# A change to a kernel

A Trainium2 kernel in Tile. Each change is traced through the code before it is run; then its result is given, and at the end why.

## The inputs

From the reference program:

~~~python
D_MODEL = 1024
BATCH = 1
SEQ = 2048
DEPTH = 1
N_META = 16
BLOCK = 128
PAD = BLOCK - N_META
HEAD_DIM = 64
SB_HEADS = 8
SB_WIDTH = SB_HEADS * HEAD_DIM
SWA_Q_HEADS = 16
SWA_KV_HEADS = 2
SWA_GROUP = SWA_Q_HEADS // SWA_KV_HEADS
SWA_WIDTH = SWA_Q_HEADS * HEAD_DIM
SWA_KV_WIDTH = SWA_KV_HEADS * HEAD_DIM
WINDOW = 128
ROPE_THETA = 10000.0
RMS_EPS = 1e-6
SPLITS = (SB_WIDTH, SB_WIDTH, SB_WIDTH, SWA_WIDTH, SWA_KV_WIDTH, SWA_KV_WIDTH, SB_WIDTH, SWA_WIDTH, D_MODEL, D_MODEL)
IN_COLS = sum(SPLITS)
kernel_name = "hybrid_stickbreak_swa_sink_gated"
_drawn_inputs = setup_inputs
def setup_inputs(seed: int = 0) -> dict:
    key = jax.random.key(seed)
    ks = jax.random.split(key, 10)
    f32 = jnp.float32
    x = jax.random.normal(ks[0], (BATCH, SEQ, D_MODEL), f32)
    meta_tokens = jax.random.normal(ks[1], (N_META, D_MODEL), f32)
    norm_gain = 1.0 + 0.02 * jax.random.normal(ks[2], (DEPTH, D_MODEL), f32)
    w_in = jax.random.normal(ks[3], (DEPTH, D_MODEL, IN_COLS), f32) * D_MODEL ** -0.5
    w_branch_sb = jax.random.normal(ks[4], (DEPTH, SB_WIDTH, D_MODEL), f32) * SB_WIDTH ** -0.5
    w_branch_swa = jax.random.normal(ks[5], (DEPTH, SWA_WIDTH, D_MODEL), f32) * SWA_WIDTH ** -0.5
    w_out = jax.random.normal(ks[6], (DEPTH, D_MODEL, D_MODEL), f32) * D_MODEL ** -0.5
    attn_sinks = jax.random.normal(ks[7], (DEPTH, SWA_Q_HEADS), f32)
    final_norm_gain = 1.0 + 0.02 * jax.random.normal(ks[8], (D_MODEL,), f32)
    return {"x": x, "meta_tokens": meta_tokens, "norm_gain": norm_gain, "w_in": w_in,
            "w_branch_sb": w_branch_sb, "w_branch_swa": w_branch_swa, "w_out": w_out,
            "attn_sinks": attn_sinks, "final_norm_gain": final_norm_gain}
def setup_inputs(seed=0):
    import zlib
    import numpy as np
    out = dict(_drawn_inputs(seed))
    spreads = {}
    factors = {'meta_tokens': 4.942, 'norm_gain': 8.0, 'attn_sinks': 8.0, 'final_norm_gain': 3.0}
    for name, (base, spread) in spreads.items():
        noise = np.random.default_rng([zlib.crc32(name.encode()), seed]).standard_normal(out[name].shape)
        drawn = base * np.exp(spread * noise) if base else spread * noise
        out[name] = __import__('jax').numpy.asarray(drawn.astype(out[name].dtype))
    for name, factor in factors.items():
        out[name] = (out[name] * factor).astype(out[name].dtype)
    return out
~~~

## The kernel

This version passes the check below. Parts that the changes do not touch are left out, as marked.

~~~python
from contextlib import ExitStack
import concourse.bass as bass
import concourse.tile as tile
from concourse import mybir
from concourse._compat import with_exitstack
F32 = mybir.dt.float32
F32R = mybir.dt.float32r
I32 = mybir.dt.int32
AF = mybir.ActivationFunctionType
ALU = mybir.AluOpType
AX = mybir.AxisListType
PSUM = bass.MemoryType.PSUM
DRAM = bass.MemoryType.DRAM
P = 128
D = 1024
KT = D // P
SEQ = 2048
NM = 16
GT = 512
RW = GT + NM
NB = SEQ // P
EPS = 1e-6
# ... lines 23 to 30 left out
AB = 6
QW = 6.0
SB = 4
FAST = 16
IDLE = 13
PLAIN = 2
FIRST = (2.0, 3.0)
C_SBQ, C_SBK, C_SBV, C_SWQ, C_SWK, C_SWV, C_SBZ, C_SWZ, C_GSB, C_GSW = (
    0, 512, 1024, 1536, 2560, 2688, 2816, 3328, 4352, 5376)
def f32(ap):
    return ap.bitcast(F32)
@with_exitstack
def tile_kernel(ctx, tc, x, xt, meta, metat, gain, w_in, w_sb, w_sw, w_out, sinks, fgain,
                cost, sint, ident_c, sel_c, out):
    nc = tc.nc
    V, A, G, T = nc.vector, nc.scalar, nc.gpsimd, nc.tensor
    def DMA(dst, src):
        return nc.sync.dma_start(*(t.bitcast(F32) if t.dtype == F32R else t for t in (dst, src)))
    ctx.enter_context(tc.manual_schedule(engines={mybir.EngineType.PE}))
    cp = ctx.enter_context(tc.tile_pool(name="const", bufs=1, side="left"))
    dp = ctx.enter_context(tc.tile_pool(name="dram", bufs=1, space=DRAM))
    pp = ctx.enter_context(tc.tile_pool(name="ps", bufs=1, space=PSUM))
    def ps(tag):
        return pp.tile([P, 512], F32, tag=tag, name="ps_" + tag, bufs={"g": 2, "z": 2, "t": 2, "o": 2}[tag])
# ... lines 55 to 61 left out
    cp.tile([P, 88], F32, name="pad")
# ... lines 63 to 67 left out
    vm = cp.tile([P, 4, 2, P], F32R, name="vm")
    wm = [cp.tile([P, GT], F32R, name=f"wm{i}") for i in range(2)]
# ... lines 70 to 76 left out
    def dram(name, shape, dt=F32):
        return dp.tile(shape, dt, tag=name, name=name)
# ... lines 79 to 102 left out
    def evac_split(h, l, acc, scale=1.0):
        A.activation(h, acc, AF.Copy, scale=scale)
        V.scalar_tensor_tensor(l, acc, scale, f32(h), op0=ALU.mult, op1=ALU.subtract)
    def rsqrt(r, ssq, pool, mid=lambda: None, t=None):
        V.tensor_scalar(ssq, ssq, 1.0 / D, EPS, op0=ALU.mult, op1=ALU.add)
        A.activation(r, ssq, AF.Ln)
        A.activation(r, r, AF.Exp, scale=-0.5)
# ... lines 110 to 112 left out
        V.tensor_tensor(t, r, r, op=ALU.mult)
        V.tensor_tensor(t, t, ssq, op=ALU.mult)
        V.tensor_scalar(t, t, -0.5, 1.5, op0=ALU.mult, op1=ALU.add)
        V.tensor_tensor(r, r, t, op=ALU.mult)
    clock = [0.0]
    def weave(main, side, ratio, credit=0.0):
# ... lines 119 to 140 left out
        for _ in chain(*gens):
            pass
    wp = ctx.enter_context(tc.tile_pool(name="w", bufs=1, side="right"))
# ... lines 144 to 146 left out
        raw = wp.tile([P, KT, P], F32, tag="raw", name="raw", bufs=2)[:, :w.shape[2], :]
# ... lines 148 to 153 left out
        wh, wl = (wp.tile([P, KT, P], F32R, tag=t, name=t, bufs=3)[:, :n, :] for t in ("wh", "wl"))
        key = w.name, c0
        if key in kept:
# ... lines 157 to 159 left out
        raw = load(c0, w) if raw is None else raw
# ... lines 161 to 184 left out
        V.tensor_tensor(a, a, b, op=ALU.mult)
        h, l = ring(), ring()
        A.copy(h, a)
        V.tensor_tensor(l, a, f32(h), op=ALU.subtract)
# ... lines 189 to 194 left out
        V.tensor_tensor(t, h, l, op=ALU.mult)
        h, l = h.bitcast(F32R), l.bitcast(F32R)
        A.copy(h, t)
        V.tensor_tensor(l, t, f32(h), op=ALU.subtract)
# ... lines 199 to 201 left out
        V.tensor_tensor(l, t, f32(h), op=ALU.subtract)
    def slots(tiles):
        it = iter(tiles)
        return lambda: next(it)
    def columns(t):
        return t.rearrange("p a b c -> p (a b c)")
# ... lines 208 to 212 left out
        for name, kk, g in (("b11", k, ga), ("b21", k + HK, ga), ("t1", k, gb), ("b22", k + HK, gb)):
# ... lines 214 to 216 left out
        b11, b21, b12, b22 = (stg() for _ in names)
# ... lines 218 to 223 left out
        t3 = free()
        V.tensor_tensor(t3, b22, b12, op=ALU.subtract)
        V.tensor_tensor(b12, b12, b11, op=ALU.subtract)
        part_split(*blk["t1", k], b12)
        part_split(*blk["b22", k], b22)
        V.tensor_tensor(b22, b22, b12, op=ALU.subtract)
        V.tensor_tensor(b21, b21, b22, op=ALU.subtract)
# ... lines 231 to 239 left out
        w = [wp.tile([P, KT, P], F32R, tag=t, name=t, bufs=3) for t in ("wh", "wl")]
        parts = [[t[:, i * HK:(i + 1) * HK] for t in w] for i in range(2)]
        for (h, l), src in zip(parts, srcs):
            A.copy(h, src)
        for (h, l), src in zip(parts, srcs):
# ... lines 245 to 253 left out
        V.tensor_tensor(r, low[0], low[1], op=ALU.add)
        V.tensor_tensor(q, r, one[0], op=ALU.subtract)
        yield
        w = fill(r, q)
        V.tensor_tensor(q, one[1], q, op=ALU.subtract)
        V.tensor_tensor(r, one[0], low[0], op=ALU.subtract)
# ... lines 260 to 263 left out
        V.tensor_tensor(r, low2[0], low2[1], op=ALU.add)
        V.tensor_tensor(q, r, two[0], op=ALU.subtract)
        yield
        w = fill(r, low[1])
        V.tensor_tensor(r, two[1], q, op=ALU.subtract)
        yield w
        w = fill(q, r)
        V.tensor_tensor(q, two[0], low2[0], op=ALU.subtract)
        yield w
        yield fill(q, low2[1])
    def branch_by_pairs(groups, blk, ahead, part, bank, new, gate_of, before, during, early):
        ga, gb = groups
        n, m = iter(range(14)), iter(range(14))
        def product(acc, w, name, start=False, stop=False):
            wh, wl = w
            for k in range(HK):
                h, l = blk[name, k]
                T.matmul(acc, lhsT=wh[:, k, :], rhs=h, start=start and k == 0, stop=False, skip_group_check=True)
                T.matmul(acc, lhsT=wh[:, k, :], rhs=l, start=False, stop=False, skip_group_check=True)
                T.matmul(acc, lhsT=wl[:, k, :], rhs=h, start=False, stop=stop and k == HK - 1, skip_group_check=True)
# ... lines 284 to 291 left out
        def close(d, z, w):
            gt = gate_of(d, ga)
            product(z, w, "t4", stop=True)
            t = part[d, ga] = new(d, ga)
            V.tensor_tensor(t, z, gt, op=ALU.mult)
# ... lines 297 to 301 left out
        rest = lambda: None
        for c in (0, 4):
# ... lines 304 to 345 left out
            if early:
                product(zb, ahead[0][0], "t2")
                keep(b, gb, zb)
            close(a + 1, za, w[1])
            w = step()
            if not early:
                product(zb, w[0], "t2")
                keep(b, gb, zb)
            middle()
            product(x, w[1], "b22", stop=True)
            gated_sum(b, gb, x)
            w = step()
            product(zb, w[0], "t3")
            gated_sum(b + 1, gb, zb)
# ... lines 360 to 366 stand in the diff
        def bank():
            return ps("gzt"[next(banks) % 3])
        def ringr(dt=F32R):
            return cp.tile([P, GT], dt, tag="R", name="ringr", bufs=29)
        def small(tag, bufs):
            return cp.tile([P, GT], F32, tag=tag, name=tag, bufs=bufs)
        for tag, shape, n in (("ssq", [P, 2, 2], 4), ("rs", [P, 2], 4), ("nwt", [P, 4], 2)):
            for _ in range(n):
                cp.tile(shape, F32, tag=tag, name=tag, bufs=n)
        fg = cp.tile([P, D], F32, name="fg")
# ... lines 377 to 389 left out
        def raw_tile():
            return cp.tile([P, D], F32, tag="xr", name="res", bufs=3)
# ... lines 392 to 397 left out
        def next_half(ga, gb):
# ... lines 399 to 475 left out
            raws = [quarters(load(d * P, w_sw)) for d in (0, 2)]
# ... lines 477 to 496 left out
            low.extend(squarish(small("a", AB)) for _ in range(2))
            for i, t in enumerate(low):
                DMA(t, w_sw[1][:, i * HK:(i + 1) * HK])
            yield
            next(gen[0])
            yield
            with tc.issue_after(last_x[0]):
                for name in ("t2", "b22"):
                    for k in range(HK):
                        fetch((name, k), ringr)
            yield
            late_splits(*(("t2", k) for k in range(HK)))
# ... lines 509 to 514 stand in the diff
        for half, groups in enumerate(halves):
            part, merged, wo = {}, {}, {}
# ... lines 517 to 523 stand in the diff
                if later is None:
                    low_part()
                else:
                    later.append(low_part)
            osb = {}
            ga, gb = groups
            gates = [(d + c, g) for c in (0, 4) for d, g in
                     ((0, ga), (2, ga), (0, gb), (1, gb), (1, ga), (2, gb), (3, gb), (3, ga))]
            loaded_gates = []
            def more_gates(n):
                while len(loaded_gates) < n and gates:
                    d, g = gates.pop(0)
                    gt = small("gt", 3)
                    DMA(gt, gw[d][g])
                    loaded_gates.append(((d, g), gt))
            def gate_of(d, g):
                more_gates(3)
                key, gt = loaded_gates.pop(0)
# ... lines 542 to 611 left out
            first_of, after = [], []
            second = [None]
            def during(n):
# ... lines 615 to 618 left out
                if n in (1, 2, 3):
                    keys = sorted(away)
                    if half:
                        keys = [(t, k) for t in ("t3", "t4") for k in range(HK)]
                    a, b = ((0, 3, 5, 7), (0, 2, 4, 8))[half][n - 1:n + 1]
                    late_splits(*keys[a:b])
                elif n in (4, 5, 6, 7 + half):
                    other_branch((4, 5, 6, 7 + half).index(n), groups[0], ringr)
                elif n in (9, 11, 12, 13):
                    other_branch((9, 11, 12, 13).index(n), groups[1], ringl)
            in_r = {(d, ga) for d in ((0, 2, 3, 4, 6), (0, 2, 3))[half]} | {(2, gb)}
            new = lambda d, g: (ringr if (d, g) in in_r else ringl)(F32)
            if half == 0:
                hand.enter_context(tc.manual_schedule(engines={mybir.EngineType.Activation, mybir.EngineType.DVE}))
            rest = [branch_by_pairs(groups, blk, ahead, part, bank, new, gate_of, before, during, half == 1)]
# ... lines 634 to 643 stand in the diff
                project(acc, ws_of[d], [osb[k, g] for k in range(4)])
                for f in rest:
                    f()
                rest = []
                gt = small("gt", 3)
                loaded[0] = DMA(gt, gs[d][g]).ins
# ... lines 650 to 666 stand in the diff
                    pair = cp.tile([P, 2, 2], F32, tag="ssq", name="ssq2", bufs=4)
                    def normed(*ts, g=g, t0=t0, pair=pair, res=res):
                        a = ts[0] - t0
                        sums = pair[:, a:a + len(ts), 0]
                        V.tensor_tensor(sums, sums, pair[:, a:a + len(ts), 1], op=ALU.add)
                        rs = cp.tile([P, 2], F32, tag="rs", name="rs2", bufs=4)[:, :len(ts)]
                        rsqrt(rs, sums, cp)
                        for n, t in enumerate(ts):
                            row = g * GT + t * P
                            for ch in range(2):
# ... lines 677 to 684 stand in the diff
                        cs = slice(ch * GT, (ch + 1) * GT)
                        row = g * GT + t * P
                        if ch == 0:
# ... lines 688 to 751 stand in the diff
    xh, xl = {}, {}
    for tag, shape, n in (("ssq", [P, 2, 4], 3), ("rs", [P, 4], 2), ("rs8", [P, 8], 1), ("nwt", [P, 4], 2)):
        for _ in range(n):
            tp.tile(shape, F32, tag=tag, name=tag, bufs=n)
    def tmp(dt=F32, rows=P):
        return tp.tile([rows, GT], dt, tag="tmp", name="tmp", bufs=9)
    def ring_x(dt=F32):
        return tp.tile([P, GT], dt, tag="xs", name="xs", bufs=XS)
    def sums():
        return tp.tile([P, 2, 4], F32, tag="ssq", name="ssq", bufs=3)
    def squares(src, rows, n):
        ssq = sums()
# ... lines 764 to 769 left out
    def scales(ssq, rows, n, tag="rs", mid=lambda: None):
        V.tensor_tensor(ssq[:rows, 0, :n], ssq[:rows, 0, :n], ssq[:rows, 1, :n], op=ALU.add)
        rs = tp.tile([P, 4], F32, tag=tag, name="rs", bufs=2)
# ... lines 773 to 775 left out
        acc = ps("t")
# ... lines 777 to 779 left out
    def scale_rows(rs, rb=None):
# ... lines 781 to 784 left out
    def x_tiles(key, n):
        xh[key] = xp.tile([P, KT, GT], F32R, tag=f"xh{n}", name="xh")
        xl[key] = xp.tile([P, KT, GT], F32R, tag=f"xl{n}", name="xl")
# ... lines 788 to 803 left out
        rows = spread(rs, NM, 1)
        V.tensor_tensor(t, t, gn.unsqueeze(2).to_broadcast([P, KT, NM]), op=ALU.mult)
        V.tensor_tensor(t, t, rows.unsqueeze(1).to_broadcast([P, KT, NM]), op=ALU.mult)
# ... lines 807 to 809 left out
    def gemm(acc, w, g, more=False, low_last=False):
        wh, wl = w
# ... lines 812 to 829 left out
    def meta_cols(ms, bank="o"):
# ... lines 831 to 833 left out
    def col_tile(w, g, use, first=False, bank="g", mbank="o"):
        acc = ps(bank)
# ... lines 836 to 881 left out
        V.tensor_tensor(lv, mv, f32(hv), op=ALU.subtract)
    pending, soon, late = [], [], []
    def flush(queue):
        todo = queue[:]
# ... lines 886 to 946 left out
    def tiles_by_tile(makes, groups, meta=False, bank="g"):
# ... lines 948 to 960 left out
    waiting = []
# ... lines 962 to 969 left out
        kk = sp.tile([P, 4, 9 * P], F32R, name="kk")
# ... lines 971 to 1210 left out
            r = bp.tile([P, RW], F32, tag="row", name="row", bufs=12)
# ... lines 1212 to 1234 left out
            wh = bp.tile([P, GT], F32R, tag="wh", name="wth", bufs=3)
            wl = bp.tile([P, GT], F32R, tag="wl", name="wtl", bufs=3)
# ... lines 1237 to 1294 left out
    HK = KT // 2
# ... lines 1296 to 1302 left out
        V.tensor_tensor(t, h0, h1, op=ALU.subtract)
        V.tensor_tensor(e, l0, l1, op=ALU.subtract)
        V.tensor_tensor(t, t, e, op=ALU.add)
# ... lines 1306 to 1310 left out
        t2, t3, t4 = [tuple(pool.tile([P, HK, GT], F32R, tag=f"{n}{s}", name=f"{n}{s}") for s in "hl")
                      for n in ("t2", "t3", "t4")]
        t1 = (xh[gb], xl[gb])
# ... lines 1314 to 1337 left out
    def combined_anew(ga, gb, rs, pool, short):
        ts = [tuple(pool.tile([P, HK, GT], F32R, tag=f"{n}{s}", name=f"{n}{s}") for s in "hl")
              for n in ("t1", "t2", "t3", "t4")]
        put_by = []
        def steps():
# ... lines 1343 to 1348 left out
            for k in range(KT):
                one = normal(gb, k, bs[k], rb)
                next(one)
                drain(last)
# ... lines 1353 to 1355 left out
            drain(last)
# ... lines 1357 to 1389 left out
    def pair_weights(c, d, pool, out, begin=False):
        raws, whole = [], []
# ... lines 1392 to 1395 left out
        a11, a12, a21, a22 = (r[:, j:j + HK, :] for r in raws for j in (0, HK))
        r1, r2, r3, r4 = (tmp().rearrange("p (k c) -> p k c", k=HK) for _ in range(4))
        s2, s1, s3, s4 = ([pool.tile([P, HK, P], F32R, tag="s" + i, name="s" + i, bufs=SB) for i in "hl"] for _ in range(4))
        V.tensor_tensor(r1, a21, a22, op=ALU.add)
        V.tensor_tensor(r2, r1, a11, op=ALU.subtract)
# ... lines 1401 to 1403 left out
        V.tensor_tensor(r3, a11, a21, op=ALU.subtract)
# ... lines 1405 to 1408 left out
        V.tensor_tensor(r4, a12, r2, op=ALU.subtract)
# ... lines 1410 to 1417 left out
        out.extend([(h1[:, :HK, :], l1[:, :HK, :]), (h1[:, HK:, :], l1[:, HK:, :]), (h2[:, HK:, :], l2[:, HK:, :]),
                    s1, s2, s3, s4])
    def sums_ahead(gs_, rs, short):
        ssqs = [sums() for _ in gs_]
        todo = [(g, ssq, i, f) for g, ssq in zip(gs_, ssqs) for i in range(4) for f in range(2)]
        while todo:
            for g, ssq, i, f in todo[:4]:
                t = ring_x()
                DMA(t, x[g * GT + i * P:g * GT + (i + 1) * P, f * GT:(f + 1) * GT])
                A.activation(t, t, AF.Square, accum_out=ssq[:, f, i:i + 1])
            del todo[:4]
            yield
        t, u = (short()[:, :8] for _ in range(2))
# ... lines 1431 to 1436 stand in the diff
        b22 = xh[gb][:, HK:, :], xl[gb][:, HK:, :]
        banks = iter(range(1 << 30))
        def product(a, b):
            acc = ps("gzt"[next(banks) % 3])
            (wh, wl), (h, l) = a, b
            for k in range(HK):
                T.matmul(acc, lhsT=wh[:, k, :], rhs=h[:, k, :], start=k == 0, stop=False)
                T.matmul(acc, lhsT=wh[:, k, :], rhs=l[:, k, :], start=False, stop=False)
                T.matmul(acc, lhsT=wl[:, k, :], rhs=h[:, k, :], start=False, stop=k == HK - 1)
            return acc
        def add(t, acc, u):
            V.tensor_tensor(t, acc, u, op=ALU.add)
        def gate_out(dst, t, silu):
# ... lines 1450 to 1456 left out
        for n, ((_, cdst, csilu), (_, ddst, dsilu)) in enumerate(pairs):
            a11, a12, a22, s1, s2, s3, s4 = nxt
            end = n + 1 == len(pairs)
            if n and not end:
                nxt = []
                drain(pair_weights(pairs[n + 1][0][0], pairs[n + 1][1][0], pool, nxt))
# ... lines 1463 to 1467 left out
            if not n:
                nxt = []
                ordered()
                drain(pair_weights(pairs[1][0][0], pairs[1][1][0], pool, nxt))
# ... lines 1472 to 1491 left out
    halves = ([2, 3], [0, 1])
    g0, g1 = halves[0]
    hand = ExitStack()
    hand.enter_context(tc.manual_schedule(engines={mybir.EngineType.DVE}))
    queue = ExitStack()
    queue.enter_context(tc.manual_schedule(engines={mybir.EngineType.SP}))
    with (tc.tile_pool(name="start", bufs=1, side="left") as bp,
          tc.manual_schedule(engines={mybir.EngineType.Activation})):
        hsplit[0] = vsplit[0] = True
        raws, accs, ms = [], {}, [None] * 3
# ... lines 1502 to 1511 left out
        def square(t, ssq, i, f=0):
            A.activation(t, t, AF.Square, accum_out=ssq[:, f, i:i + 1])
        def products(g, n, tag):
            accs[g, n] = ps(tag)
            drain(gemm(accs[g, n], ts[n][0], ("u", g), low_last=(g, n) == (g0, 0)))
# ... lines 1517 to 1544 left out
        raw = wp.tile([P, KT, P], F32, tag="raw", name="raw", bufs=2)
        raws.extend(bp.tile([P, GT], F32, tag="raw0", name="raw0", bufs=KT) for k in range(KT))
# ... lines 1547 to 1550 left out
        ts = [sbt[0]()]
# ... lines 1552 to 1574 left out
        rs = scales(ssq0, P, 4)
# ... lines 1576 to 1583 left out
        todo = blocks(g1)
# ... lines 1585 to 1616 left out
        raw = load(C_SWQ)
        pair = wp.tile([P, KT, P], F32, tag="raw", name="raw", bufs=2).rearrange("p k c -> p (k c)")
# ... lines 1619 to 1639 left out
    held = pending[:]
    del pending[:]
    for half, groups in enumerate(halves):
        gts = [lambda spec=spec: gate(*spec) for spec in specs[half]]
        if half == 1:
            with tc.tile_pool(name="fast1", bufs=1, side="left") as bp:
                byhand, hand = ExitStack(), ExitStack()
# ... lines 1647 to 1649 left out
                ts = [mk() for mk in sbt[:3]]
                *sums_x, late_lows, side = combined_anew(*groups, rs1, bp, short)
                pairs = list(zip(swz[::2], swz[1::2]))
                nxt = []
                first_pair = pair_weights(pairs[0][0][0], pairs[0][1][0], bp, nxt, True)
                side = chain(mixed(side, first_pair, (6, 7, 9)), first_pair)
                next(side)
                ts.append(gts.pop(0)())
                many = iter((1, 2, 1, 2, 2, 2, 1, 2))
                banks = iter("gzgzgzgz")
                for tiles in (ts[:3], ts[3:]):
                    for g in groups:
                        for w, use, _ in tiles:
                            drain(lagged(col_tile(w, g, use, bank=next(banks))))
                            for _ in range(next(many)):
                                next(side, None)
                drain(side)
                def rest():
                    for h, l, t in late_lows:
# ... lines 1669 to 1675 stand in the diff
            begun = []
            few = 2 if m else 3
            vsplit[0] = True
            sw_k, sw_v, sw_q, attend, ending, sel = window(half, groups, sp)
            if m:
                late_consts(sel)
                for j, t in put_off:
                    DMA(j, t)
                put_off = None
                queue.close()
            q = [[lambda p=p: sw_q(p) for p in (2 * s, 2 * s + 1)] for s in range(4)]
            steps = [(s, g) for s in range(4) for g in groups]
            if m:
                (wk, use_k, _), (wv, use_v, _), (wq, use_q, _) = sw_k(), sw_v(), sw_q(0)
                hold[0] = True
                drain(col_tile(wk, g0, use_k), col_tile(wv, g0, use_v), col_tile(wq, g0, use_q, bank="z"))
# ... lines 1692 to 1708 left out
            else:
                for mk, gs_ in ((sw_k, groups), (sw_v, groups), *((f, groups[:1]) for f in q[0])):
                    w, use, _ = mk()
                    for g in gs_:
                        drain(lagged(col_tile(w, g, use, bank=("g", "z")[len(begun) % 2])))
# ... lines 1714 to 1721 left out
            drain(side)
# ... lines 1723 to 1728 left out
        with tc.tile_pool(name=f"sb{half}", bufs=1, side="left") as bp:
# ... lines 1730 to 1739 left out
            drain(side)
        if half == 0:
            with tc.tile_pool(name="fast", bufs=1, side="left") as bp:
# ... lines 1743 to 1746 left out
                with tc.manual_schedule(engines={mybir.EngineType.Activation}):
# ... lines 1748 to 1760 left out
                    drain(sums_x[4])
# ... lines 1762 to 1767 left out
        else:
            ringl = rings()
            blk, away = {}, {}
            def pieces():
                made = [ringl(F32) for _ in range(43)]
                ring = slots([*(t.bitcast(F32R) for t in made[4:]), wm[0], wm[1], columns(vm[:, 0:2])])
# ... lines 1774 to 1778 left out
                for k in range(HK):
# ... lines 1780 to 1785 left out
                    if k == 3:
                        raws = [quarters(load(d * P, w_sw)) for d in (0, 2)]
# ... lines 1788 to 1796 left out
            blocks, ahead = [], []
            side = pieces()
            byhand = ExitStack()
            byhand.enter_context(tc.manual_schedule(engines={mybir.EngineType.Activation, mybir.EngineType.DVE}))
            next(side)
            made_w = [gts[rest]()]
            for mk in (*gts[rest + 1:], None):
                if mk:
                    made_w.append(mk())
                w, use, _ = made_w.pop(0)
                for g in groups:
                    drain(lagged(col_tile(w, g, use)))
                    next(side)
# ... lines 1810 to 1816 stand in the diff
    import numpy as np
    import concourse.bacc as bacc
    from concourse.bass_utils import run_bass_kernel_spmd
    a = {k: np.asarray(v) for k, v in inputs.items()}
    half = 32
    inv = np.power(10000.0, (-np.arange(half, dtype=np.float32) / np.float32(half)).astype(np.float64)).astype(np.float32)
    pos = np.arange(SEQ + NM - 1, -1, -1, dtype=np.float32)
    ang = (pos[None, :] * inv[:, None]).astype(np.float64)
    sin = np.sin(ang).astype(np.float32)
# ... lines 1826 to 1854 left out
~~~

## The check

Each version is built for the chip and then run in the instruction-level simulator with its race detector on. The run must end, and the outputs must be finite and agree with the reference within bounds. A version can fail by a data race, a semaphore race, a deadlock, NaN or inf, wrong values, a read of memory that it has not written, or a refusal by the build. The simulator fills memory that was never written with NaN and refuses most reads of bytes that still belong to an earlier tile. Tile gives a tile its slot at its first write; tiles of one tag take their slots in the order in which the code first writes them, while other ready work may be reordered; a deadlock over slots is found when the kernel is built.

## Change 1, to the kernel above

~~~diff
--- before.py
+++ after.py
@@ -360,7 +360,7 @@
             middle()
             rest = lambda d=b + 1, z=zb, w=w[1]: close(d, z, w)
         return rest
-    def finish(ringl, blk, away, blocks, ahead):
+    def finish(ringl, blk, away, blocks, ahead, out_sums):
         cp = cst.enter_context(tc.tile_pool(name="wb", bufs=1, side="right"))
         banks = iter(range(1 << 30))
         loaded = [None]
@@ -509,6 +509,205 @@
             late_splits(*(("b22", k) for k in range(2)))
             yield
             yield
+        def by_quads(ga, gb, raws, a11, a12, a22, b11, b21, res, gone):
+            places = {}
+            def lend(*tiles):
+                return iter([t for pair in tiles for t in pair])
+            def fetched(name, it, src):
+                places[name] = [(next(it), next(it)) for _ in range(HK)]
+                for (h, l), s in zip(places[name], src):
+                    DMA(f32(l), s)
+            def own(name, it):
+                places[name] = [(next(it), next(it)) for _ in range(HK)]
+            def weight_sums(name):
+                return [out_sums[name, k] for k in range(HK)]
+            c11, c12, c21, c22 = ([raws[d, g] for d in ds] for ds, g in (
+                (range(HK), ga), (range(HK, KT), ga), (range(HK), gb), (range(HK, KT), gb)))
+            osb_tiles, extra = lend(*gone), []
+            for tag in ("wh", "wl"):
+                for _ in range(3):
+                    u = columns2(wp.tile([P, KT, P], F32R, tag=tag, name=tag, bufs=3))
+                    extra.extend((u[:, :GT], u[:, GT:]))
+            extra = iter(extra)
+            own("s1", osb_tiles)
+            fetched("t1", osb_tiles, weight_sums("t1"))
+            own("s2", extra)
+            def summed(dst, a, b, op, key=None):
+                def f():
+                    V.tensor_tensor(dst, a, b, op=op)
+                    if key:
+                        name, k = key
+                        A.copy(places[name][k][0], dst)
+                return f
+            def low_of(name, k, src, copies=None):
+                def f():
+                    h, l = places[name][k]
+                    V.tensor_tensor(l, src, f32(h), op=ALU.subtract)
+                    if copies:
+                        high(copies, k)
+                return f
+            def high(name, k):
+                h, l = places[name][k]
+                A.copy(h, f32(l))
+            def low_there(name, k, copies=None):
+                def f():
+                    h, l = places[name][k]
+                    V.tensor_tensor(l, f32(l), f32(h), op=ALU.subtract)
+                    if copies:
+                        high(copies, k)
+                return f
+            ks = range(HK)
+            todo = [summed(c22[k], c21[k], c22[k], ALU.add, ("s1", k)) for k in ks]
+            todo += [low_of("s1", k, c22[k], "t1") for k in ks]
+            todo += [summed(c21[k], c11[k], c21[k], ALU.subtract) for k in ks]
+            todo += [low_there("t1", k) for k in ks]
+            todo += [summed(c11[k], c22[k], c11[k], ALU.subtract, ("s2", k)) for k in ks]
+            todo += [low_of("s2", k, c11[k], "t2") for k in ks]
+            todo += [low_there("t2", k) for k in ks]
+            todo += [summed(c12[k], c12[k], c11[k], ALU.subtract, ("s4", k)) for k in ks]
+            todo += [low_of("s4", k, c12[k], "b22") for k in ks]
+            todo += [low_there("b22", k) for k in ks]
+            def s3_high(k):
+                A.copy(places["s3"][k][0], c21[k])
+            def s3_low(k):
+                def f():
+                    if k == 0:
+                        for j in ks:
+                            s3_high(j)
+                    low_of("s3", k, c21[k], "t3")()
+                return f
+            todo += [s3_low(k) for k in ks]
+            todo += [low_there("t3", k, "t4") for k in ks]
+            todo += [low_there("t4", k) for k in ks]
+            def work(n=3):
+                for f in todo[:n]:
+                    f()
+                del todo[:n]
+            zs_ = [ps("o"), ps("t"), ps("o"), ps("t")]
+            xs_ = [ps("g"), ps("z"), ps("g"), ps("z")]
+            def product(acc, a, b, t, start=False, stop=False, c=slice(0, GT)):
+                ts = slice(t * P, (t + 1) * P)
+                for k in range(HK):
+                    (ah, al), (bh, bl) = a[k], b[k]
+                    T.matmul(acc[:, c], lhsT=ah[:, ts], rhs=bh[:, c], start=start and k == 0, stop=False, skip_group_check=True)
+                    T.matmul(acc[:, c], lhsT=ah[:, ts], rhs=bl[:, c], start=False, stop=False, skip_group_check=True)
+                    T.matmul(acc[:, c], lhsT=al[:, ts], rhs=bh[:, c], start=False, stop=stop and k == HK - 1, skip_group_check=True)
+            def add(g, t, ch, acc):
+                r = res[g, t][ch]
+                V.tensor_tensor(r, acc, r, op=ALU.add)
+                return r
+            ssq = {}
+            def square(g, t, ch, acc):
+                if (g, t) not in ssq:
+                    ssq[g, t] = cp.tile([P, 2, 2], F32, tag="ssq", name="ssq2", bufs=4)[:, 0]
+                A.activation(acc, res[g, t][ch], AF.Square, accum_out=ssq[g, t][:, ch:ch + 1])
+            def norm(g, t):
+                sq = ssq[g, t]
+                q = cp.tile([P, 2], F32, tag="rs", name="rs2", bufs=4)
+                r, u = q[:, :1], q[:, 1:]
+                V.tensor_tensor(sq[:, :1], sq[:, :1], sq[:, 1:], op=ALU.add)
+                V.tensor_scalar(sq[:, :1], sq[:, :1], 1.0 / D, EPS, op0=ALU.mult, op1=ALU.add)
+                A.activation(r, sq[:, :1], AF.Ln)
+                A.activation(r, r, AF.Exp, scale=-0.5)
+                yield
+                V.scalar_tensor_tensor(u, r, r, sq[:, :1], op0=ALU.mult, op1=ALU.mult)
+                V.tensor_scalar(u, u, -0.5, 1.5, op0=ALU.mult, op1=ALU.add)
+                V.tensor_tensor(r, r, u, op=ALU.mult)
+                for ch in range(2):
+                    c = res[g, t][ch]
+                    V.scalar_tensor_tensor(c, c, r, fg[:, ch * GT:(ch + 1) * GT], op0=ALU.mult, op1=ALU.mult)
+                    row = g * GT + t * P
+                    DMA(out[row:row + P, ch * GT:(ch + 1) * GT], c)
+                yield
+            rows = range(4)
+            for t in rows:
+                product(xs_[t], a12, b21, t, True, True)
+                add(ga, t, 0, xs_[t])
+                work()
+            again = lend(*a12, *b21)
+            fetched("t2", again, weight_sums("t2"))
+            fetched("b22", again, [w_out[0, k * P:(k + 1) * P, GT:] for k in range(HK, KT)])
+            for t in rows:
+                product(zs_[t], a11, b11, t, True)
+                add(ga, t, 0, zs_[t])
+                work()
+            for t in rows:
+                square(ga, t, 0, xs_[t])
+            again = lend(*a11, *b11)
+            own("s4", again)
+            fetched("t3", again, weight_sums("t3"))
+            for t in rows:
+                product(xs_[t], places["s1"], places["t1"], t, True)
+                add(gb, t, 1, xs_[t])
+                work()
+            own("s3", lend(*places["s1"]))
+            fetched("t4", lend(*places["t1"]), weight_sums("t4"))
+            for t in rows:
+                product(zs_[t], places["s2"], places["t2"], t)
+                add(ga, t, 1, zs_[t])
+                work()
+            for t in rows:
+                product(xs_[t], places["s4"], places["b22"], t, stop=True)
+                add(ga, t, 1, xs_[t])
+                square(ga, t, 1, xs_[t])
+                work()
+            lag = []
+            for t in rows:
+                product(zs_[t], places["s3"], places["t3"], t)
+                add(gb, t, 1, zs_[t])
+                square(gb, t, 1, xs_[t])
+                work()
+                for n in lag:
+                    next(n)
+                lag = [norm(ga, t)]
+                next(lag[0])
+            t = 3
+            rf = small("gt", 3), small("gt", 3)
+            s0 = cp.tile([P, 2], F32, tag="rs", name="rs2", bufs=4)[:, :1]
+            V.tensor_scalar(s0, ssq[gb, t][:, 1:], 1.0 / D, EPS, op0=ALU.mult, op1=ALU.add)
+            V.tensor_tensor(rf[1], res[gb, t][1], fg[:, GT:], op=ALU.mult)
+            for t in rows[:3]:
+                product(zs_[t], a22, places["t4"], t, stop=True)
+                add(gb, t, 0, zs_[t])
+                square(gb, t, 0, zs_[t])
+                for n in lag:
+                    next(n)
+                lag = [norm(gb, t)]
+                next(lag[0])
+            t = 3
+            sum_of = ssq[gb, t][:, :1]
+            for i, c in enumerate((slice(0, GT // 2), slice(GT // 2, GT))):
+                product(zs_[t], a22, places["t4"], t, stop=True, c=c)
+                r = res[gb, t][0][:, c]
+                V.tensor_tensor(r, zs_[t][:, c], r, op=ALU.add)
+                if i == 0:
+                    A.activation(zs_[t][:, c], r, AF.Square, accum_out=sum_of)
+                V.tensor_tensor(rf[0][:, c], r, fg[:, c], op=ALU.mult)
+                if i == 0:
+                    for n in lag:
+                        next(n)
+                    s2 = cp.tile([P, 2], F32, tag="rs", name="rs2", bufs=4)[:, :1]
+                    V.tensor_scalar(s2, sum_of, 1.0 / D, s0, op0=ALU.mult, op1=ALU.add)
+                    s0 = s2
+                    sum_of = cp.tile([P, 2, 2], F32, tag="ssq", name="ssq2", bufs=4)[:, 0, :1]
+                else:
+                    A.activation(zs_[t][:, c], r, AF.Square, accum_out=sum_of)
+            row = gb * GT + t * P
+            q = cp.tile([P, 2], F32, tag="rs", name="rs2", bufs=4)
+            rs, u = q[:, :1], q[:, 1:]
+            A.activation(rs, sum_of, AF.Ln, bias=s0, scale=1.0 / D)
+            A.activation(rs, rs, AF.Exp, scale=-0.5)
+            V.tensor_scalar(u, sum_of, 1.0 / D, s0, op0=ALU.mult, op1=ALU.add)
+            V.scalar_tensor_tensor(u, rs, rs, u, op0=ALU.mult, op1=ALU.mult)
+            V.tensor_scalar(u, u, -0.5, 1.5, op0=ALU.mult, op1=ALU.add)
+            a, b = rf[1], rf[0]
+            A.activation(a, a, AF.Copy, scale=rs)
+            V.tensor_scalar(b, b, rs, u, op0=ALU.mult, op1=ALU.mult)
+            DMA(out[row:row + P, :GT], b)
+            A.activation(a, a, AF.Copy, scale=u)
+            A.dma_start(out[row:row + P, GT:], a)
+        def columns2(t):
+            return t.rearrange("p k c -> p (k c)")
         gen = [blocks]
         outputs_left, last_x = [], [None]
         hand = ExitStack()
@@ -517,7 +716,7 @@
             def out_weights(k, ch, later=None):
                 raw = small("a", AB)
                 loaded[0] = DMA(raw, w_out[0, k * P:(k + 1) * P, ch * GT:(ch + 1) * GT]).ins
-                ring = ringl if k < ((0, 2), (1, 3))[half][ch] else ringr
+                ring = fresh if half else ringl if k < (0, 2)[ch] else ringr
                 h, l = wo[k, ch] = ring(), ring()
                 A.copy(h, raw)
                 low_part = lambda: V.tensor_tensor(l, raw, f32(h), op=ALU.subtract)
@@ -634,10 +833,19 @@
             before(14)
             if half == 0:
                 DMA(fg, fgain.to_broadcast([P, D]))
-            for d in range(2):
-                out_weights(d, 0)
-            ws_of = {}
-            for d, g in [(d, g) for ds in ([0, 1], *([d] for d in range(2, 8))) for g in groups for d in ds]:
+            if half:
+                names = "t2", "b22", "t3", "t4"
+                dead = iter([wm[0], wm[1], columns(vm[:, 0:2]), columns(vm[:, 2:4]),
+                             *(t for name in names for k in range(HK) for t in blk[name, k]), *(ringl() for _ in range(4))])
+                fresh = lambda: next(dead)
+                order, turn = (0, 4, 1, 5, 2, 6, 3, 7), [(4 + j) % 8 for j in range(8)]
+            else:
+                order = turn = range(8)
+            turn = iter(turn)
+            for _ in range(2):
+                out_weights(next(turn), 0)
+            ws_of, raws, res = {}, {}, {}
+            for d, g in [(d, g) for ds in (order[:2], *([d] for d in order[2:])) for g in groups for d in ds]:
                 if d not in ws_of:
                     ws_of[d] = weights(d * P, w_sb)
                 acc = bank()
@@ -650,17 +858,44 @@
                 V.tensor_tensor(gt, acc, gt, op=ALU.mult)
                 t = part[d, g]
                 V.tensor_tensor(t, gt, t, op=ALU.add)
-                mh, ml = merged[d, g] = ringl(), ringl()
-                A.copy(mh, t)
+                raws[d, g] = t
+                lows = []
+                if not half or g == ga or d >= HK:
+                    ring = fresh if half else ringl
+                    mh, ml = merged[d, g] = ring(), ring()
+                    A.copy(mh, t)
+                    lows.append(lambda ml=ml, t=t, mh=mh: V.tensor_tensor(ml, t, f32(mh), op=ALU.subtract))
                 for f in after:
                     f()
-                after[:] = [lambda ml=ml, t=t, mh=mh: V.tensor_tensor(ml, t, f32(mh), op=ALU.subtract)]
-                if g == groups[1] and d < 6:
-                    out_weights(d + 2, 0, after)
+                after[:] = lows
+                k = next(turn, None) if g == gb else None
+                if k is not None:
+                    out_weights(k, 0, after)
+                if half and (d, g) == (6, ga):
+                    for i in range(4):
+                        row = ga * GT + i * P
+                        u = raw_tile() if i < 3 else columns2(wp.tile([P, KT, P], F32, tag="raw", name="raw", bufs=2))
+                        DMA(u, x[row:row + P, :])
+                        res[ga, i] = u[:, :GT], u[:, GT:]
             for f in after:
                 f()
             del after[:]
-            side = next_half(*halves[1]) if half == 0 else iter(())
+            if half:
+                u = columns2(wp.tile([P, KT, P], F32, tag="raw", name="raw", bufs=2))
+                res[gb, 0] = u[:, :GT], u[:, GT:]
+                for i in range(1, 4):
+                    res[gb, i] = small("a", AB), small("a", AB)
+                for i in range(4):
+                    row = gb * GT + i * P
+                    for ch in (1, 0):
+                        DMA(res[gb, i][ch], x[row:row + P, ch * GT:(ch + 1) * GT])
+                by_quads(ga, gb, raws, *([merged[d, g] for d in ds] for ds, g in (
+                    (range(HK), ga), (range(HK, KT), ga), (range(HK, KT), gb))),
+                    [wo[k, 0] for k in range(HK)], [wo[k, 0] for k in range(HK, KT)], res,
+                    [osb[k, g] for g in groups for k in range(4)])
+                hand.close()
+                return
+            side = next_half(*halves[1])
             for g in groups:
                 for t0 in range(0, 4, 2):
                     res, ssq, scaled_by = {}, {}, {}
@@ -677,8 +912,7 @@
                                 cs = slice(ch * GT, (ch + 1) * GT)
                                 V.scalar_tensor_tensor(res[t][:, cs], res[t][:, cs], rs[:, n:n + 1], fg[:, cs], op0=ALU.mult, op1=ALU.mult)
                             DMA(out[row:row + P, :], res[t])
-                    end = (half, g, t0) == (1, groups[1], 2)
-                    final = (half, g, t0) == (0, groups[1], 2)
+                    final = (g, t0) == (groups[1], 2)
                     paired = (g, t0) in ((groups[0], 0), (groups[1], 2))
                     order = [(n, t) for n in range(2) for t in (t0, t0 + 1)]
                     for ch, t in order if paired else sorted(order, key=lambda o: o[1]):
@@ -688,64 +922,31 @@
                             res[t] = cp.tile([P, D], F32, tag="xr", name="res", bufs=3)
                             last_x[0] = DMA(res[t], x[row:row + P, :]).ins
                         ts = slice(t * P, (t + 1) * P)
-                        last = end and t == 3
                         if ch == 0:
                             ssq[t] = pair[:, t - t0]
-                        sum_of = ssq[t][:, ch:ch + 1]
-                        if last:
-                            rf = scaled_by[ch] = small("a", AB)
-                        for i, c in enumerate((slice(0, GT // 2), slice(GT // 2, GT)) if last and ch else (slice(0, GT),)):
-                            acc = bank()[:, :c.stop - c.start]
-                            for k in range(KT):
-                                (mh, ml), (wh, wl) = merged[k, g], wo[k, ch]
-                                T.matmul(acc, lhsT=mh[:, ts], rhs=wh[:, c], start=k == 0, stop=False)
-                                T.matmul(acc, lhsT=mh[:, ts], rhs=wl[:, c], start=False, stop=False)
-                                T.matmul(acc, lhsT=ml[:, ts], rhs=wh[:, c], start=False, stop=k == KT - 1)
-                            r = res[t][:, cs][:, c]
-                            V.tensor_tensor(r, acc, r, op=ALU.add)
-                            if last:
-                                V.tensor_tensor(rf[:, c], r, fg[:, cs][:, c], op=ALU.mult)
-                            if i:
-                                s2 = cp.tile([P, 1], F32, tag="rs", name="rs2", bufs=4)
-                                V.tensor_scalar(s2, sum_of, 1.0 / D, s0, op0=ALU.mult, op1=ALU.add)
-                                s0, sum_of = s2, cp.tile([P, 2], F32, tag="ssq", name="ssq2", bufs=4)[:, 0:1]
-                            A.activation(acc, r, AF.Square, accum_out=sum_of)
+                        acc = bank()
+                        for k in range(KT):
+                            (mh, ml), (wh, wl) = merged[k, g], wo[k, ch]
+                            T.matmul(acc, lhsT=mh[:, ts], rhs=wh, start=k == 0, stop=False)
+                            T.matmul(acc, lhsT=mh[:, ts], rhs=wl, start=False, stop=False)
+                            T.matmul(acc, lhsT=ml[:, ts], rhs=wh, start=False, stop=k == KT - 1)
+                        r = res[t][:, cs]
+                        V.tensor_tensor(r, acc, r, op=ALU.add)
+                        A.activation(acc, r, AF.Square, accum_out=ssq[t][:, ch:ch + 1])
                         if (g, t, ch) == (groups[0], 0, 0):
                             for k in range(KT):
                                 out_weights(k, 1)
-                        if (end or final) and ch and t == t0:
+                        if final and ch and t == t0:
                             normed(t)
                         if not ch or t == t0 or final or not paired:
                             next(side, None)
                         if ch and not paired:
                             normed(t)
-                        if last:
-                            if ch == 0:
-                                s0 = cp.tile([P, 1], F32, tag="rs", name="rs2", bufs=4)
-                                V.tensor_scalar(s0, ssq[t][:, 0:1], 1.0 / D, EPS, op0=ALU.mult, op1=ALU.add)
-                    if half and (g, t0) == (groups[0], 0):
-                        hand.close()
                     if final:
                         outputs_left.append(lambda f=normed, t=t0: f(t + 1))
-                    elif not end and paired:
+                    elif paired:
                         normed(t0, t0 + 1)
                         next(side, None)
-                    for t in (t0, t0 + 1):
-                        row = g * GT + t * P
-                        if end and t == 3:
-                            s1 = sum_of
-                            rs, u = (cp.tile([P, 1], F32, tag="rs", name="rs2", bufs=4) for _ in range(2))
-                            A.activation(rs, s1, AF.Ln, bias=s0, scale=1.0 / D)
-                            A.activation(rs, rs, AF.Exp, scale=-0.5)
-                            V.tensor_scalar(u, s1, 1.0 / D, s0, op0=ALU.mult, op1=ALU.add)
-                            V.scalar_tensor_tensor(u, rs, rs, u, op0=ALU.mult, op1=ALU.mult)
-                            V.tensor_scalar(u, u, -0.5, 1.5, op0=ALU.mult, op1=ALU.add)
-                            a, b = scaled_by[0], scaled_by[1]
-                            A.activation(a, a, AF.Copy, scale=rs)
-                            V.tensor_scalar(b, b, rs, u, op0=ALU.mult, op1=ALU.mult)
-                            DMA(out[row:row + P, GT:], b)
-                            A.activation(a, a, AF.Copy, scale=u)
-                            A.dma_start(out[row:row + P, :GT], a)
     fst = ExitStack()
     xp = fst.enter_context(tc.tile_pool(name="x", bufs=1, side="right"))
     tp = fst.enter_context(tc.tile_pool(name="tmp", bufs=1, side="right"))
@@ -1431,6 +1632,20 @@
         for n, ssq in enumerate(ssqs):
             V.tensor_tensor(t[:, 4 * n:4 * n + 4], ssq[:, 0], ssq[:, 1], op=ALU.add)
         rsqrt(rs, t, tp, t=u)
+    out_sums = {}
+    def output_weight_sums():
+        for k in range(HK):
+            b11, b12, b22, b21 = (ring_x() for _ in range(4))
+            for t, (kk, ch) in ((b11, (k, 0)), (b12, (k, 1)), (b22, (k + HK, 1)), (b21, (k + HK, 0))):
+                DMA(t, w_out[0, kk * P:(kk + 1) * P, ch * GT:(ch + 1) * GT])
+            V.tensor_tensor(b11, b12, b11, op=ALU.subtract)
+            V.tensor_tensor(b12, b22, b12, op=ALU.subtract)
+            V.tensor_tensor(b22, b22, b11, op=ALU.subtract)
+            V.tensor_tensor(b21, b21, b22, op=ALU.subtract)
+            for name, t in (("t1", b11), ("t2", b22), ("t3", b12), ("t4", b21)):
+                out_sums[name, k] = dram(f"o{name}{k}", [P, GT])
+                DMA(out_sums[name, k], t)
+            yield
     def gate_pairs(ga, gb, pairs, pool, sums_x, nxt, ordered, along, between):
         t1, t2, t3, t4 = sums_x[:4]
         b11, b21 = ((xh[ga][:, j:j + HK, :], xl[ga][:, j:j + HK, :]) for j in (0, HK))
@@ -1669,7 +1884,7 @@
                         V.tensor_tensor(l, t, f32(h), op=ALU.subtract)
                     byhand.close()
                 hand.close()
-                gate_pairs(*groups, pairs, bp, sums_x, nxt, rest, iter(()), lambda: None)
+                gate_pairs(*groups, pairs, bp, sums_x, nxt, rest, output_weight_sums(), lambda: None)
             mid.close()
         with tc.tile_pool(name=f"swa{half}", bufs=1, side="left") as sp:
             m = half == 0
@@ -1810,7 +2025,7 @@
             A.preload_act_table_set("natural_log_exp_and_others")
             byhand.close()
     fst.close()
-    finish(ringl, blk, away, blocks[0], ahead)
+    finish(ringl, blk, away, blocks[0], ahead, out_sums)
     cst.close()
 _OUT = (2048, 1024)
 def kernel(**inputs):
~~~

### Trace

1. The hunks in order.
   - `finish` gains `out_sums`.
   - New `by_quads`: seven quadrant products in banks o, t, g, z. Tags touched are wh/wl, `ssq` (4), `rs` (4), `gt` (3).
   - `out_weights` uses `fresh` in half 1.
   - The projection loop gets `order`, `turn`, `dead`, `raws`, `res`, and x loads into tags xr, raw, a.
   - Half 1 calls `by_quads` and returns. The old row loop is cut to half 0.
   - `output_weight_sums` writes 16 DRAM tiles and goes into `gate_pairs`.
   - The `finish` call passes `out_sums`.

2. Is the algebra sound? In `output_weight_sums`, b11 becomes B12-B11 = T1, b12 becomes B22-B12 = T3, b22 becomes B22-T1 = T2, and b21 becomes B21-T2 = -T4. In `todo`, c22 = A21+A22 = S1, c21 = A11-A21 = S3, c11 = S1-A11 = S2, c12 = A12-S2 = S4.
   - Rows ga, ch 0 get A12·B21 + A11·B11.
   - `zs_` then adds S2·T2 and goes to (ga,1). `xs_` restarts with S1·T1 for (gb,1), adds S4·B22, and goes to (ga,1).
   - `zs_` adds S3·T3 for (gb,1), then A22·(-T4) for (gb,0).
   
   All four quadrants are right.

3. Do PSUM bits survive? The Trainium skill's PSUM page says that a matmul without the first flag adds where the bit is set, and that VectorE/ScalarE writes leave bits alone. The scratch `square(ga, t, 0, xs_[t])` precedes the `start=True` of S1·T1. No engine writes `xs_` between that and S4·B22, and none writes `zs_` before its last product. For t=3 the scratch in columns 0-255 leaves columns 256-511 intact. The bank count is g 2, z 2, o 2, t 2 = 8, each `ps` tag at its two buffers. This holds.

4. Does `fresh` run out? `dead` has 4 + 4·4·2 + 4 = 40 tiles. Uses are weights 8·2 = 16, merged ga 8·2 = 16, and merged gb with d ≥ 4, 4·2 = 8. The sum is 40. `turn` gives 2 before the loop and 6 on gb trips, 8 in all. Exact. In ring R the visible half 1 tiles are t2 and b22 (16), osb of ga (8) and four parts, 28 against 29. The left ring's size and the placement of t3/t4 are left out.

5. Does `work()` finish pieces in time? There are 13 groups of 4, so 52 items, three a call.
   - After the P2 loop 12 are done, after P1 24, after S1·T1 36, after S2·T2 48. The rest follow in the S4 loop.
   - S1 and T1 lows are items 4-7 and 12-15, before trip 24. S2 and T2 end at item 27, before 36. S4 and B22 end at 39, before 48. T4 ends at 51.
   - `places["t2"]` exists from 12 on and is first used at item 20. `s4` exists from 24 and is used at 28. `s3` and `t4` exist from 36 and are used at 40 and 44.
   
   Every name is made before use.

6. Tags for the residuals. `a`: 2·3 = 6 tiles against AB = 6, after the last `after` subtraction. `xr`: 3 of 3. `raw`: one is held from (6,ga), then `res[gb,0]` follows. With slots taken from a free pool this fits. `gt`: `rf` takes two of three.

7. Does `ssq` fit in four buffers? The maker is `ssq[g, t] = cp.tile([P, 2, 2], F32, tag="ssq", name="ssq2", bufs=4)[:, 0]`, once for each (g,t). The loop `for t in rows: square(ga, t, 0, xs_[t])` makes (ga,0) to (ga,3): four tiles, each first written by an ACT `accum_out`. All stay needed, since `square(ga, t, 1, ...)` writes their second column in the S4 loop and `norm(ga, t)` reads them later.

8. Who frees one before the fifth? First trip of the S3·T3 loop, t=0: `product`, `add(gb, 0, 1, ...)`, `square(gb, 0, 1, xs_[0])`. The key (gb,0) is new, so a fifth tile is created and first written by this ACT Square. `work()` is empty by now and `lag` is `[]`. Only then comes `lag = [norm(ga, t)]; next(lag[0])`, holding the first DVE reads of ssq[ga,0] and ACT `A.activation(r, sq[:, :1], AF.Ln)`. Its last reader, `V.scalar_tensor_tensor(u, r, r, sq[:, :1], ...)`, comes a trip later, at t=1, after `square(gb, 1, 1, ...)`.

9. Could ACT run the Ln first and close this? Half 0 enters `hand.enter_context(tc.manual_schedule(engines={Activation, DVE}))`. The removed line closed `hand` in half 1 after the first row pair, and the new close stands after `by_quads(...)`. So ACT and DVE keep code order in `by_quads`. ACT's Square(gb,0) waits for an `ssq` slot, the slot waits for the release of ssq[ga,0], that waits for Ln(ga,0), and Ln stands behind Square(gb,0) on ACT. (ga,1), (ga,2) and (ga,3) have even later readers. No slot comes from half 0's pairs, since those share the same four buffers. The cycle closes.

10. The remaining places, briefly. The `rs` tag has at most `q` of the lagging norm, the next `q` and `s0`, within 4. The DMAs for t2, b22, t3 and t4 wait for PE products already issued, so these add no cycle. The final row keeps rf[1] as ch 1 and writes it to `GT:`, and rf[0] to `:GT`. These match. `output_weight_sums` reads its DRAM tiles back under the same names.

11. Weighing. The arithmetic, the PSUM use and the `todo` timing hold. The unseen ring size is an open but unsupported doubt. The fifth live `ssq` tile against four buffers, with ACT in fixed code order, is a cycle on every schedule and would be met when the build assigns slots. The forecast is a deadlock over slots.

Verdict before the run: it deadlocks (chance of passing: 7 in 100).

### Result

The version deadlocked.

~~~text
DeadlockException: Deadlock detected!
Tile ssq2_22820 (needed by I-22821, InstActivation from kernel.py::603) is waiting for a slot of tag 'ssq' of pool 'wb' (bufs=4); all of that tag's slots are held by ssq2_22583, ssq2_22585, ssq2_22587, ssq2_22589.
If the tiles on a line above must be live at the same time, raise bufs= for their tag or give some of them another tag.
  line 2066, in kernel: with tile.TileContext(nc, schedule_with_timeline_sim=True) as tc:
~~~

## Trying a fix

Steps 8 and 9 found it: `ssq2_22820`, wanted by activation I-22821, is the (gb,0) tile, and the four holders are the ga rows. Each ga norm has to finish before the matching gb Square; starting norms one row earlier keeps the lag and four buffers.

~~~diff
--- before.py
+++ after.py
@@ -652,14 +652,16 @@
                 square(ga, t, 1, xs_[t])
                 work()
-            lag = []
+            lag = [norm(ga, 0)]
+            next(lag[0])
             for t in rows:
                 product(zs_[t], places["s3"], places["t3"], t)
                 add(gb, t, 1, zs_[t])
+                for n in lag:
+                    next(n)
+                lag = [norm(ga, n) for n in rows[t + 1:t + 2]]
+                for n in lag:
+                    next(n)
                 square(gb, t, 1, xs_[t])
                 work()
-                for n in lag:
-                    next(n)
-                lag = [norm(ga, t)]
-                next(lag[0])
             t = 3
             rf = small("gt", 3), small("gt", 3)
~~~

Before Square(gb,t) the code now issues the last reader of ssq[ga,t], so each gb row takes a released slot. The final `sum_of` follows norm(gb,0), finished a trip after it began, so it has a slot too. In `rs` one ga tile is unfinished at a time. No space is added. The remaining risk is a second fault hidden behind this deadlock, in slots, races or values. Chance of passing: 77 in 100.

The patched version was refused by the build.

~~~text
DOES NOT COMPILE: [INTERNAL_ERROR] [NCC_INLA001] Unhandled exception with message: === BIR verification failed ===
Reason: Instruction output is consumed by FP32r matmult I-5042 but is not rounded to FP32r
Instruction: I-22507
Opcode: DMACopy
Instruction Source: (DMACopy: I-22507)Source Kernel "kernel:"File "kernel.py",line 48
Output index: 0
Argument AP:
Access Pattern: [[512,128],[1,512]]
Offset: 0
Memory Location: {wm1_77}@SB<0,8672>(128x2048)#Internal DebugInfo: <wm1_77||[128, 512]>
[cut]
~~~

### A second try, on top of the first

The deadlock no longer shows; a refusal that it hid does. The build says that DMACopy I-22507 writes `wm1_77` unrounded while FP32r matmult I-5042 reads that tile. `dead` starts with `wm[0], wm[1]`, and the first weight, k=4, takes them as `wo[4, 0]`. `by_quads` lends b21 to "b22", so `DMA(f32(l), s)` puts raw `w_out` rows into wm1. The later subtraction rounds them, but the build judges the DMA's own output. The message is cut. The t1 and t2 fetches come earlier in the code and are not named; they read DRAM tiles, so the external source or wm1 itself is likely what differs. The rows need a place that no matmul reads. `extra` has 12 halves and s2 takes 8; the four left are staging.

~~~diff
--- before.py
+++ after.py
@@ -547,11 +547,12 @@
                         high(copies, k)
                 return f
+            staged = {}
             def high(name, k):
                 h, l = places[name][k]
-                A.copy(h, f32(l))
+                A.copy(h, staged.get((name, k), f32(l)))
             def low_there(name, k, copies=None):
                 def f():
                     h, l = places[name][k]
-                    V.tensor_tensor(l, f32(l), f32(h), op=ALU.subtract)
+                    V.tensor_tensor(l, staged.get((name, k), f32(l)), f32(h), op=ALU.subtract)
                     if copies:
                         high(copies, k)
@@ -627,5 +628,8 @@
             again = lend(*a12, *b21)
             fetched("t2", again, weight_sums("t2"))
-            fetched("b22", again, [w_out[0, k * P:(k + 1) * P, GT:] for k in range(HK, KT)])
+            own("b22", again)
+            for k in ks:
+                staged["b22", k] = f32(next(extra))
+                DMA(staged["b22", k], w_out[0, (k + HK) * P:(k + HK + 1) * P, GT:])
             for t in rows:
                 product(zs_[t], a11, b11, t, True)
~~~

The raw rows now land in the last two `wl` tiles, which no matmul reads, and ACT and DVE write b22's pairs as F32R, wm and vm included. The slots are already part of that tag, and projection releases them, so no space is added. If the build also objects to DMAs of t1 to t4 into matmul tiles, the patch falls short; the message named none of these. Races and values also remain untested. Chance of passing: 72 in 100.

The patched version passed the check.

The pass confirms that both faults are gone for the check; the patched version was not run on a chip. The patch cures the refusal for the check, and t1 to t4 still arrive by DMA in F32R tiles, so what set b22 apart stays a guess. "has to finish" is too strong: it is enough that no step up to the last read of `ssq[ga, t]` waits for Square(gb,t), and each `ssq` tile keeps an unused half. With the patch, Square(gb,t) waits for that last read; at t=3 the scaling of the ga row may still come later.

## Why change 1 failed

Two rules decide the case. Where all slots of a tag are held, the first write of a new tile needs a slot whose readers do not themselves wait for that write, through the code order of an engine or through data; that follows from the slot limit and the code order. Before the change, one `pair` served two row tiles, and `hand.close()` came after the first row pair.

The second rule comes from the build: raw rows of `w_out` may not be loaded unrounded into a tile that an FP32r matmul reads, though the loads of t1 to t4 from DRAM tiles into such tiles passed. A later rounding did not satisfy it here. `out_weights` had kept to it by loading raw rows of `w_out` into an "a" tile and giving the ring only the results of `A.copy` and the subtraction.

On a chip. The build stops while the instructions are being ordered, so no program exists and nothing reaches a chip.

On a chip. The build stops while the instructions are being ordered, so no program exists and nothing reaches a chip.

The trace in hindsight. The forecast was right. Step 8 decided it, with step 7's count of four live tiles and step 9's fixed ACT and DVE order.

A sentence of step 10 is wrong, without bearing on the forecast: it says that `output_weight_sums` reads its DRAM tiles back, but it only writes them, and `weight_sums` in `by_quads` hands them to the loads under the same keys. Step 10's list for `rs` omits `s2` and the last `q`, yet its bound within 4 holds in code order. Step 7 names one maker of `ssq` tiles and leaves out the later tile for `sum_of`, which does not touch the cycle.

The trace also left a gap: it followed when b22 is loaded, not whether raw rows may be put in a matmul's tile, and the first try showed the refusal behind the deadlock.

Step 4's ring count of 28 rests partly on where `other_branch` puts its tiles, and step 6's `raw` slots on the body of `weights`, both left out. The tries changed neither, and the patched version passed, so those slots suffice; the exact counts remain unprinted.

To carry over. When a loop over row tiles is rebuilt so that per-row statistics stay live across several products, count the live tiles of their tag against `bufs`, and check that no step up to the last read of the tile to be released waits for the first write of the next tile, through data or on an engine kept in code order. When a matmul's tile is lent to a load, check also that the build accepts unrounded data there.
